# A change to a kernel

A Trainium2 kernel in raw Bass. Each change is traced through the code before it is run; then its result is given, and at the end why.

## The inputs

From the reference program:

~~~python
D_MODEL = 1024
BATCH = 1
SEQ = 256
DEPTH = 1
POOL_WIDTH = D_MODEL // 2
POOL_WINDOWS = (2, 4, 8, 16)
N_POOL_GROUPS = 4
POOL_GROUP = POOL_WIDTH // N_POOL_GROUPS
HEAD_DIM = 64
N_Q_HEADS = (D_MODEL // 2) // HEAD_DIM
N_KV_HEADS = N_Q_HEADS // 4
Q_PER_KV = N_Q_HEADS // N_KV_HEADS
ATTN_WIDTH = N_Q_HEADS * HEAD_DIM
KV_WIDTH = N_KV_HEADS * HEAD_DIM
WINDOW = 128
BLOCK = 128
N_BUCKETS = 32
MAX_DISTANCE = 128
N_EXPERTS = 32
TOP_K = 4
D_FF = D_MODEL
SWIGLU_LIMIT = 7.0
SWIGLU_ALPHA = 1.702
RMS_EPS = 1e-5
IN_WIDTH = POOL_WIDTH + ATTN_WIDTH + 2 * KV_WIDTH + 2 * D_MODEL
SPLITS = (POOL_WIDTH,
          POOL_WIDTH + ATTN_WIDTH,
          POOL_WIDTH + ATTN_WIDTH + KV_WIDTH,
          POOL_WIDTH + ATTN_WIDTH + 2 * KV_WIDTH,
          POOL_WIDTH + ATTN_WIDTH + 2 * KV_WIDTH + D_MODEL)
kernel_name = "hybrid_pool_swa_sink_moe"
_drawn_inputs = setup_inputs
def setup_inputs(seed: int = 0) -> dict:
    key = jax.random.key(seed)
    ks = jax.random.split(key, 20)
    f32 = jnp.float32
    n = lambda k, shape, s: jax.random.normal(k, shape, f32) * s
    return {
        "x": n(ks[0], (BATCH, SEQ, D_MODEL), 1.0),
        "norm1_g": 1.0 + n(ks[1], (DEPTH, D_MODEL), 0.02),
        "w_in": n(ks[2], (DEPTH, D_MODEL, IN_WIDTH), D_MODEL ** -0.5),
        "pool_w": n(ks[3], (DEPTH, N_POOL_GROUPS, POOL_GROUP, POOL_GROUP), POOL_GROUP ** -0.5),
        "pool_scale": 1.0 + n(ks[4], (DEPTH, POOL_WIDTH), 0.02),
        "w_pool_proj": n(ks[5], (DEPTH, POOL_WIDTH, D_MODEL), POOL_WIDTH ** -0.5),
        "sinks": n(ks[6], (DEPTH, N_Q_HEADS), 1.0),
        "w_attn_proj": n(ks[7], (DEPTH, ATTN_WIDTH, D_MODEL), ATTN_WIDTH ** -0.5),
        "w_out": n(ks[8], (DEPTH, D_MODEL, D_MODEL), D_MODEL ** -0.5),
        "norm2_g": 1.0 + n(ks[9], (DEPTH, D_MODEL), 0.02),
        "w_router": n(ks[10], (DEPTH, D_MODEL, N_EXPERTS), D_MODEL ** -0.5),
        "b_router": n(ks[11], (DEPTH, N_EXPERTS), 0.01),
        "w_up": n(ks[12], (DEPTH, N_EXPERTS, D_MODEL, 2 * D_FF), D_MODEL ** -0.5),
        "b_up": n(ks[13], (DEPTH, N_EXPERTS, 2 * D_FF), 0.01),
        "w_down": n(ks[14], (DEPTH, N_EXPERTS, D_FF, D_MODEL), D_FF ** -0.5),
        "b_down": n(ks[15], (DEPTH, N_EXPERTS, D_MODEL), 0.01),
        "rel_bias": n(ks[16], (N_BUCKETS, N_Q_HEADS), 0.5),
        "final_g": 1.0 + n(ks[17], (D_MODEL,), 0.02),
    }
def setup_inputs(seed=0):
    import zlib
    import numpy as np
    out = dict(_drawn_inputs(seed))
    spreads = {}
    factors = {'sinks': 2.829, 'b_up': 8.0, 'b_down': 8.0, 'final_g': 2.871}
    for name, (base, spread) in spreads.items():
        noise = np.random.default_rng([zlib.crc32(name.encode()), seed]).standard_normal(out[name].shape)
        drawn = base * np.exp(spread * noise) if base else spread * noise
        out[name] = __import__('jax').numpy.asarray(drawn.astype(out[name].dtype))
    for name, factor in factors.items():
        out[name] = (out[name] * factor).astype(out[name].dtype)
    return out
~~~

## The kernel

This version passes the check below. Parts that the changes do not touch are left out, as marked.

~~~python
import math
from contextlib import ExitStack
import numpy as np
import concourse.bass as bass
from concourse import mybir
F32 = mybir.dt.float32
I32 = mybir.dt.int32
ALU = mybir.AluOpType
ACT = mybir.ActivationFunctionType
AX = mybir.AxisListType
P = 128
D = 1024
SEQ = 256
TT = SEQ // P
KD = D // P
POOL_WIDTH = 512
POOL_WINDOWS = (2, 4, 8, 16)
NG = len(POOL_WINDOWS)
PAD = max(POOL_WINDOWS)
HEADS, KV_HEADS, HD = 8, 2, 64
ATTN_WIDTH = HEADS * HD
KW = ATTN_WIDTH // P
WINDOW = 128
N_BUCKETS, MAX_DISTANCE = 32, 128
MASKED = -1e30
E, TOP_K = 32, 4
LIMIT, ALPHA, EPS = 7.0, 1.702, 1e-5
SLOTS = P // 2
PASSES = E // 2
ROUNDS = SEQ // SLOTS - 1
LISTED = 16
NJ, CH = 4, 512
CF = CH // 2
UNRANKED = 1024.0
R = 10
SLOT = KD * CH
LANDED = 32
C_U, C_KV, C_Q, C_GP, W_POOL, C_GPA, W_ATTN, C_GA, C_GA2, W_OUT0, W_OUT1 = range(11)
MIXER_LOADS = 11
W_IN_LOAD = [C_U, C_Q, C_KV, C_GP, C_GPA, C_GA, C_GA2]
GATE_POOL_AT = POOL_WIDTH + ATTN_WIDTH + 2 * KV_HEADS * HD
GATE_ATTN_AT = GATE_POOL_AT + D
LOADS = 12
UP_LOADS = 2 * NJ
UNROLL = 5
ALL_LOADS = MIXER_LOADS + PASSES * LOADS
UNITS = ([("vectors", "dve"), ("bias_rows", "dve")]
         + [(f"xT{m}", "dve") for m in range(4)]
         + [("u0", "dve"), ("u1", "dve"), ("kv", "dve"), ("q0", "act"), ("q1", "act")]
         + [("pool0", "act"), ("pool1", "act")]
         + [(f"scores1_{i}", "dve") for i in range(4)] + [(f"scores0_{i}", "dve") for i in range(2)]
         + [(f"gate_pool{c}", "dve") for c in range(KD - 1)]
         + [(f"probsT{i}", "act" if i % 2 else "dve") for i in range(6)]
         + [(f"gate_pool{KD - 1}", "dve"), ("attn0", "dve"), ("attn1", "dve")]
         + [(f"gate_attn{c}", "dve") for c in range(KD)]
         + [("out0", "dve"), ("out1", "dve"), ("out2", "dve"), ("x1T0", "dve"), ("x1T1", "dve"), ("logits0", "dve")]
         + [("x1T2", "dve"), ("out3", "dve"), ("x1T3", "dve"), ("logits1", "dve"), ("ranks", "dve"), ("served", "dve")])
UNIT = {name: n for n, (name, _) in enumerate(UNITS)}
def t5_bucket(dist):
    max_exact = N_BUCKETS // 2
    d = np.maximum(dist, 1).astype(np.float32)
    large = max_exact + (np.log(d / max_exact) / math.log(MAX_DISTANCE / max_exact)
                         * (N_BUCKETS - max_exact)).astype(np.int32)
    large = np.minimum(large, N_BUCKETS - 1)
    return np.where(dist < max_exact, dist, large).astype(np.int32)
def bucket_map():
    dist = 2 * WINDOW - 1 - np.arange(3 * WINDOW)
    inside = (dist >= 0) & (dist < WINDOW)
    rows = np.zeros((N_BUCKETS + 1, 3 * WINDOW), np.float32)
    rows[t5_bucket(np.clip(dist, 0, None))[inside], np.flatnonzero(inside)] = 1.0
    rows[N_BUCKETS, ~inside] = MASKED
    return rows
def hybrid_block_kernel(nc, x, norm1_g, w_in, pool_w, pool_scale, w_pool_proj, sinks, w_attn_proj,
                        w_out, norm2_g, w_router, b_router, w_up, b_up, w_down, b_down, rel_bias,
                        final_g, buckets, out):
    x_d = x.rearrange("b (t p) d -> (b t) p d", p=P)
    out_d = out.rearrange("b (t p) d -> (b t) p d", p=P)
    w_in_d, w_up_d, w_down_d = w_in[0], w_up[0], w_down[0]
    b_up_d = b_up[0].rearrange("e (j n) -> (e j) n", n=CH)
    b_down_d = b_down[0].rearrange("e (j n) -> (e j) n", n=CF)
    skew = nc.dram_tensor("skew", [P, HEADS, 3 * WINDOW], F32, kind="Internal").ap()
    with ExitStack() as ctx:
        def sb(name, shape, dt=F32):
            return ctx.enter_context(nc.sbuf_tensor(name, shape, dt))
        def sem(name):
            return ctx.enter_context(nc.semaphore(name))
        ring = sb("ring", [P, R, SLOT])
        bank = [ctx.enter_context(nc.psum_tensor(f"bank{i}", [P, CH], F32)) for i in range(8)]
        acc = sb("acc", [P, TT, D])
        h_buf = sb("h_buf", [P, 2 * D])
        hT = h_buf[:, :].rearrange("p (k t) -> p k t", k=KD)
        x1r = h_buf[:, :].rearrange("p (t d) -> p t d", t=TT)
        m_buf = sb("m_buf", [P, 2 * D])
        xr = m_buf[:, :].rearrange("p (t d) -> p t d", t=TT)
        mixedT = m_buf[:, :].rearrange("p (k t) -> p k t", k=KD)
        hid = m_buf[:, 0:D]
        hidT = m_buf[:, D:2 * D].rearrange("p (k s) -> p k s", k=KD)
        u_buf = sb("u_buf", [P, NG * (PAD + SEQ)])
        uT = u_buf[:, :].rearrange("p (g t) -> p g t", g=NG)
        pooledT = u_buf[:, 0:NG * SEQ].rearrange("p (g t) -> p g t", g=NG)
        pick = u_buf[:, 0:2 * P].rearrange("p (t s) -> p t s", t=TT)
        spread = u_buf[:, 2 * P:4 * P].rearrange("p (t s) -> p t s", t=TT)
        spreadT = u_buf[:, 4 * P:6 * P]
        extra = u_buf[:, 6 * P:6 * P + 320]
        logits = u_buf[:, D:D + TT * E].rearrange("p (t e) -> p t e", t=TT)
        z_buf = sb("z_buf", [P, D])
        zT = z_buf[:, :].rearrange("p (g t) -> p g t", g=NG)
        attnT = z_buf[:, :].rearrange("p (k t) -> p k t", k=KW)
        xgT = z_buf[:, :].rearrange("p (k s) -> p k s", k=KD)
        vectors = z_buf[0:2 * KD + KW, 0:P]
        x1T = [b[:, 0:D].rearrange("p (k t) -> p k t", k=KD) for b in (u_buf, z_buf)]
        y = sb("y", [P, D])
        swi = sb("swi", [P, 3 * CF])
        glu, lin, sig = (swi[:, n * CF:(n + 1) * CF] for n in range(3))
        bmap = swi[0:N_BUCKETS + 1, 0:3 * WINDOW]
        route = swi[:, 0:6 * TT * E].rearrange("p (n t e) -> p n t e", n=6, t=TT)
        above, equal, count_eq, chosen, expd, dist_max = (route[:, n] for n in range(6))
        pw_buf = sb("pw_buf", [P, NG * P])
        pwt = pw_buf[:, :].rearrange("p (g d) -> p g d", g=NG)
        bup = pw_buf[:, 0:CH]
        row_buf = sb("row_buf", [P, NJ * P])
        ones, before = row_buf[:, 0:P], row_buf[:, P:2 * P]
# ... lines 123 to 127 left out
        rt_buf = sb("rt_buf", [P, KD * E])
        w_rt = rt_buf[:, :].rearrange("p (k e) -> p k e", k=KD)
        bdn = rt_buf[:, 0:CF]
        b_rt = sb("b_rt", [P, E])
        small = sb("small", [P, 128])
        vecT = small[:, 0:2 * KD + KW]
        g1, g2, psc = vecT[:, 0:KD], vecT[:, KD:2 * KD], vecT[:, 2 * KD:2 * KD + KW]
        ss, std, rstd = (small[:, 20 + 2 * n:22 + 2 * n] for n in range(3))
        eps, warm = small[:, 26:27], small[:, 27:28]
        snk = small[:, 28:36]
        inv_cnt = sb("inv_cnt", [P, NG, PAD])
        head = sb("head", [P, NG, PAD])
        stat = sb("stat", [P, 5, 2, HEADS])
        rank = sb("rank", [P, TT, E])
        gate = sb("gate", [P, TT, E])
# ... lines 143 to 146 left out
        gsum, ginv = small[:, 40:42], small[:, 42:44]
        rel = small[0:N_BUCKETS + 1, 44:44 + HEADS]
        fourths = small[:, 52:52 + TT * TOP_K].rearrange("p (t k) -> p t k", t=TT)
        ss_half = small[:, 60:60 + 2 * TT].rearrange("p (t h) -> p t h", t=TT)
        x_pair = sb("x_pair", [P, LISTED], I32)
        x_off = sb("x_off", [P, LISTED])
        n_extra = sb("n_extra", [P, 1], I32)
        bias_row = y[0:HEADS, 0:3 * WINDOW]
        scores1 = ring[:, 7, 0:2048].rearrange("p (h k) -> p h k", h=HEADS)
        scores0 = ring[:, 7, 2048:3072].rearrange("p (h k) -> p h k", h=HEADS)
        band = ring[:, 8, 0:2048].rearrange("p (h k) -> p h k", h=HEADS)
        qT = ring[:, 8, 2048:3072].rearrange("p (k t) -> p k t", k=KW)
        kT = ring[:, 8, 3072:3584].rearrange("p (k t) -> p k t", k=KV_HEADS)
        vv = ring[:, 8, 3584:3840].rearrange("p (t d) -> p t d", t=TT)
        probsT1 = ring[:, 9, 0:2048].rearrange("p (h k q) -> p h k q", h=HEADS, k=2)
        probsT0 = ring[:, 9, 2048:3072].rearrange("p (h q) -> p h q", h=HEADS)
        sums = [ring[:, 9, n * 1088:(n + 1) * 1088].rearrange("p (g t) -> p g t", g=NG) for n in range(2)]
        result = x1r
# ... lines 165 to 168 left out
        vec_loaded, bias_in_loaded = sem("vec_loaded"), sem("bias_in_loaded")
        pw_loaded, sinks_loaded, router_loaded = sem("pw_loaded"), sem("sinks_loaded"), sem("router_loaded")
        bup_loaded, bdn_loaded, fin_loaded = sem("bup_loaded"), sem("bdn_loaded"), sem("fin_loaded")
        skew_written, band_loaded, stored = sem("skew_written"), sem("band_loaded"), sem("stored")
        consts = sem("consts")
        unit_done = sem("unit_done")
# ... lines 175 to 201 left out
        def emptied_at(name):
            n = UNIT[name]
            by = UNITS[n][1]
            return emptied[by], sum(b == by for _, b in UNITS[:n + 1])
        def load_at(n):
            return full[n % R], LANDED * (n // R + 1)
        up_banks, down_banks, turn_banks, scatter_banks = bank[0:2], bank[2:4], bank[4:6], bank[6:8]
        block = ctx.enter_context(nc.Block())
        @block.sync
        def _(sp):
            def load_w_in(n, c):
                wide = min(CH, w_in_d.shape[1] - c * CH)
                sp.dma_start(ring[:, n % R, 0:KD * wide].rearrange("p (k n) -> p k n", k=KD),
                             w_in_d[:, c * CH:c * CH + wide].rearrange("(k p) n -> p k n", p=P)).then_inc(full[n % R], LANDED)
            def load_rows(n, src):
                sp.dma_start(ring[:, n % R, :].rearrange("p (k n) -> p k n", n=D),
                             src.rearrange("(k p) n -> p k n", p=P)).then_inc(full[n % R], LANDED)
            def load_expert(slot, load, expert):
                dst = ring[:, slot, :]
                if load < UP_LOADS:
                    cols, half = slice(load // 2 * CH, (load // 2 + 1) * CH), slice(load % 2 * CH, (load % 2 + 1) * CH)
                    for e in range(2):
                        src = w_up_d[bass.ds(expert + e, 1), half, cols].rearrange("e (k p) n -> p (e k) n", p=P)
                        sp.dma_start(dst[:, e * SLOT // 2:(e + 1) * SLOT // 2].rearrange("p (k n) -> p k n", n=CH),
                                     src).then_inc(full[slot], LANDED // 2)
                else:
                    m = load - UP_LOADS
                    src = w_down_d[bass.ds(expert, 2), m * CF:(m + 1) * CF, :].rearrange("e (p k) n -> p e (k n)", p=P)
                    dst = dst.rearrange("p (e n) -> p e n", e=2)
                    if load < LOADS - 1:
                        sp.dma_start(dst, src).then_inc(full[slot], LANDED)
                    else:
                        sp.dma_start(dst[:, :, 0:D], src[:, :, 0:D]).then_inc(even_landed, 16)
                        sp.dma_start(dst[:, :, D:2 * D], src[:, :, D:2 * D]).then_inc(full[slot], LANDED)
            for t in range(TT):
                sp.dma_start(acc[:, t, :], x_d[t]).then_inc(x_loaded[t], 16)
# ... lines 238 to 244 left out
            load_rows(W_ATTN, w_attn_proj[0])
            sp.wait_ge(unit_done, UNIT["pool1"] + 1)
            sp.dma_start(bup, b_up_d).then_inc(bup_loaded, 16)
            sp.wait_ge(unit_done, UNIT["attn1"] + 1)
            load_w_in(C_GA, W_IN_LOAD.index(C_GA))
            load_w_in(C_GA2, W_IN_LOAD.index(C_GA2))
# ... lines 251 to 254 left out
            for load in range(LOADS):
                if load < R:
                    sp.wait_ge(unit_done, UNIT[last_use[load]] + 1)
                else:
                    sp.wait_ge(up_done, load - R + 1)
                load_expert((MIXER_LOADS + load) % R, load, 0)
            def wait_freed(g, load):
                back, g0 = load - R, 0
                if back < 0:
                    back, g0 = back + LOADS, -1
                if back < UP_LOADS:
                    sp.wait_ge(up_done, UP_LOADS * (g + g0) + (back + 1))
                else:
                    sp.wait_ge(down_done, 4 * (g + g0) + (back - UP_LOADS + 1))
            with sp.Fori(0, (PASSES - 1) // UNROLL) as i:
                for q in range(UNROLL):
# ... lines 271 to 274 left out
            sp.wait_ge(extra_ready, 1)
            extras = sp.value_load(n_extra[0:1, 0:1], min_val=0, max_val=LISTED)
            with sp.If(extras > 0):
                with sp.Fori(0, extras) as t:
                    pair = sp.value_load(x_pair[0:1, bass.ds(t, 1)], min_val=0, max_val=PASSES - 1)
                    for load in range(LOADS):
                        if load < R:
                            sp.wait_ge(down_done, (t + PASSES) * 4)
                        else:
                            sp.wait_ge(up_done, (t + PASSES) * UP_LOADS + (load - R + 1))
                        load_expert((ALL_LOADS + load - LOADS) % R, load, pair * 2)
            with sp.Else():
                pass
            sp.wait_ge(up_done, (extras + PASSES) * UP_LOADS - (UP_LOADS - 3))
            sp.dma_start(fin_g, final_g.partition_broadcast(P)).then_inc(fin_loaded, 16)
            sp.wait_ge(result_ready, 1)
            sp.dma_start(out_d[0], result[:, 0, :]).then_inc(stored, 16)
            for n in range(2):
                sp.wait_ge(result_ready, n + 2)
                sp.dma_start(out_d[1][:, n * CH:(n + 1) * CH], result[:, 1, n * CH:(n + 1) * CH]).then_inc(stored, 16)
            sp.wait_ge(stored, 16 * 3)
        @block.gpsimd
        def _(pool):
            nc.gpsimd.memset(rel[N_BUCKETS:N_BUCKETS + 1, :], 1.0).then_inc(consts, 1)
            pool.wait_ge(consts, 1)
            nc.gpsimd.memset(ident[:, :], 0.0).then_inc(consts, 1)
            nc.gpsimd.memset(eps, EPS).then_inc(consts, 1)
            pool.wait_ge(consts, 2)
            nc.gpsimd.affine_select(out=ident[:, :], in_=ident[:, :], compare_op=ALU.not_equal, fill=1.0,
                                    base=0, pattern=[[-1, P]], channel_multiplier=1).then_inc(consts, 1)
            nc.gpsimd.memset(uT[:, :, 0:PAD], 0.0).then_inc(consts, 1)
            for s in sums:
                nc.gpsimd.memset(s[:, :, 0:PAD], 0.0).then_inc(consts, 1)
            nc.gpsimd.memset(ones, 1.0).then_inc(consts, 1)
            nc.gpsimd.iota(ids_i, pattern=[[1, SLOTS]], base=0, channel_multiplier=0).then_inc(consts, 1)
            pool.wait_ge(consts, 8)
            nc.gpsimd.affine_select(out=before, in_=ones, compare_op=ALU.is_gt, fill=0.0,
                                    base=0, pattern=[[1, P]], channel_multiplier=-1).then_inc(consts, 1)
            pool.wait_ge(*emptied_at("bias_rows"))
            src = bias_row.unsqueeze(1).broadcast_to([HEADS, P, 3 * WINDOW])
            nc.gpsimd.dma_start(skew.rearrange("p h i -> h p i"), src).then_inc(skew_written, 16)
            src = uT
            for step in range(NG):
                if step == 0:
                    pool.wait_ge(*emptied_at("u1"))
                else:
                    pool.wait_ge(summed, step)
                dst, far = sums[step % 2], 1 << step
                nc.gpsimd.tensor_tensor(dst[:, step:NG, PAD:], src[:, step:NG, PAD:],
                                        src[:, step:NG, PAD - far:PAD + SEQ - far], ALU.add).then_inc(summed, 1)
                src = dst
            pool.wait_ge(skew_written, 16)
            pitch = HEADS * 3 * WINDOW
            back = bass.AP(skew.tensor, WINDOW - 1, [[pitch - 1, P], [3 * WINDOW, HEADS], [1, 2 * WINDOW]])
            nc.gpsimd.dma_start(band, back).then_inc(band_loaded, 16)
        @block.scalar
        def _(act):
            act.dma_start(rel[0:N_BUCKETS, :], rel_bias).then_inc(bias_in_loaded, 16)
            act.dma_start(bmap, buckets).then_inc(bias_in_loaded, 16)
            act.dma_start(pwt, pool_w[0].rearrange("g c d -> c g d")).then_inc(pw_loaded, 16)
            act.dma_start(snk, sinks[0].partition_broadcast(P)).then_inc(sinks_loaded, 16)
            act.dma_start(w_rt, w_router[0].rearrange("(k p) e -> p k e", p=P)).then_inc(router_loaded, 16)
            act.dma_start(b_rt[:, :], b_router[0].partition_broadcast(P)).then_inc(router_loaded, 16)
            steps = [0]
            def link(ins):
                steps[0] += 1
                ins.then_inc(act_step, 1)
                act.wait_ge(act_step, steps[0])
            act.wait_ge(consts, 3)
            for t in range(TT):
                act.wait_ge(x_loaded[t], 16)
                link(nc.scalar.activation(xr[:, t, :], acc[:, t, :], ACT.Square, accum_out=ss[:, t:t + 1]))
                nc.scalar.activation(std[:, t:t + 1], ss[:, t:t + 1], ACT.Sqrt, bias=eps,
                                     scale=1.0 / D).then_inc(std_ready, 1)
            for i in range(2):
                act.wait_ge(unit_done, UNIT[f"q{i}"] + 1)
                nc.scalar.mul(qT[:, 2 * i:2 * i + 2, :].rearrange("p k t -> p (k t)"), bank[UNIT[f"q{i}"] % 8][:, :],
                              HD ** -0.5).then_inc(emptied["act"], 1)
            for i in range(2):
                act.wait_ge(unit_done, UNIT[f"pool{i}"] + 1)
                for g in (2 * i, 2 * i + 1):
                    ins = nc.scalar.activation(pooledT[:, g, :], bank[UNIT[f"pool{i}"] % 8][:, (g % 2) * SEQ:(g % 2 + 1) * SEQ],
                                               ACT.Copy, scale=psc[:, g:g + 1])
                ins.then_inc(emptied["act"], 1)
            act.wait_ge(negmax_ready, 1)
            for b, s in enumerate((scores0, scores1)):
                for h in range(HEADS):
                    nc.scalar.activation(s[:, h, :], s[:, h, :], ACT.Exp, bias=stat[:, 1, b, h:h + 1],
                                         accum_out=stat[:, 3, b, h:h + 1])
            nc.scalar.activation(stat[:, 2], stat[:, 2], ACT.Exp).then_inc(exp_ready, 1)
            gates = [f"gate_pool{c}" for c in range(KD)] + [f"gate_attn{c}" for c in range(KD)]
            def gate_sigmoid(n):
                u = UNIT[gates[n]]
                act.wait_ge(unit_done, u + 1)
                if n >= 2:
                    act.wait_ge(*emptied_at(gates[n - 2]))
                nc.scalar.activation(swi[:, (n % 2) * CF:(n % 2 + 1) * CF], bank[u % 8][:, 0:SEQ],
                                     ACT.Sigmoid).then_inc(sig_ready, 1)
            for c in range(KD - 1):
                gate_sigmoid(c)
            for i in range(1, 6, 2):
                u = UNIT[f"probsT{i}"]
                act.wait_ge(unit_done, u + 1)
                dst = probsT1[:, 2 * i:2 * i + 2] if i < 4 else probsT0[:, 4 * (i - 4):4 * (i - 4) + 4]
                dst = dst.rearrange("p h k q -> p (h k q)") if i < 4 else dst.rearrange("p h q -> p (h q)")
                nc.scalar.copy(dst, bank[u % 8][:, :]).then_inc(emptied["act"], 1)
            for c in range(KD - 1, 2 * KD):
                gate_sigmoid(c)
            link(nc.scalar.activation(warm, eps, ACT.Sqrt))
            for t in range(TT):
                act.wait_ge(*emptied_at(f"out{2 * t + 1}"))
                link(nc.scalar.activation(x1r[:, t, :], acc[:, t, :], ACT.Square, accum_out=ss[:, t:t + 1]))
                nc.scalar.activation(std[:, t:t + 1], ss[:, t:t + 1], ACT.Sqrt, bias=eps,
                                     scale=1.0 / D).then_inc(std_ready, 1)
                act.wait_ge(rstd_ready, TT + t + 1)
                nc.scalar.activation(x1r[:, t, :], acc[:, t, :], ACT.Copy, scale=rstd[:, t:t + 1]).then_inc(x1r_ready, 1)
            link(nc.scalar.activation(warm, eps, ACT.Exp))
            act.wait_ge(unit_done, UNIT["logits1"] + 1)
            act.dma_start(bdn, b_down_d).then_inc(bdn_loaded, 16)
            act.wait_ge(centred, 1)
            nc.scalar.activation(expd, dist_max, ACT.Exp).then_inc(expd_ready, 1)
            link(nc.scalar.activation(warm, eps, ACT.Sigmoid))
            def copy_spreadT(g):
                act.wait_ge(spreadT_done, g + 1)
                nc.scalar.copy(spreadT, up_banks[0][:, 0:SEQ]).then_inc(spreadT_copied, 1)
            def copy_hidT(g, j):
                act.wait_ge(hidT_done, g * NJ + (j + 1))
                nc.scalar.copy(hidT[:, 2 * j:2 * j + 2, :].rearrange("p k s -> p (k s)"),
                               turn_banks[j % 2][:, 0:2 * P]).then_inc(hidT_copied, 1)
            def act_pass(g):
                for j in range(NJ):
                    act.wait_ge(glu_ready, g * NJ + (j + 1))
                    nc.scalar.activation(sig, glu, ACT.Sigmoid, scale=ALPHA).then_inc(sigmoid_ready, 1)
                    if j >= 1:
                        copy_hidT(g, j - 1)
                copy_hidT(g, NJ - 1)
                act.wait_ge(down0_done, g + 1)
                nc.scalar.copy(y[:, 0:CH], down_banks[0][:, :]).then_inc(y0_copied, 1)
# ... lines 413 to 423 left out
            with act.Else():
                pass
            link(nc.scalar.activation(warm, eps, ACT.Sqrt))
            for t in range(TT):
                for n in range(2):
# ... lines 429 to 431 left out
                    if n == 0:
                        link(nc.scalar.activation(late_bias[:, t:t + 1], ss_half[:, t, 0:1], ACT.Identity, bias=eps,
                                                  scale=1.0 / D))
                nc.scalar.activation(std[:, t:t + 1], ss_half[:, t, 1:2], ACT.Sqrt, bias=late_bias[:, t:t + 1],
                                     scale=1.0 / D).then_inc(std_ready, 1)
        @block.tensor
        def _(pe):
            def begin(name):
                n = UNIT[name]
                if n >= 8:
                    pe.wait_ge(*emptied_at(UNITS[n - 8][0]))
                return bank[n % 8]
            pe.wait_ge(vec_loaded, 48)
            pe.wait_ge(consts, 4)
            b = begin("vectors")
            nc.tensor.transpose(b[:, 0:2 * KD + KW], vectors, ident[0:2 * KD + KW, 0:2 * KD + KW]).then_inc(unit_done, 1)
            pe.wait_ge(bias_in_loaded, 32)
            b = begin("bias_rows")
            nc.tensor.matmul(b[0:HEADS, 0:3 * WINDOW], rel, bmap, start=True, stop=True).then_inc(unit_done, 1)
            for m in range(4):
                b = begin(f"xT{m}")
                for k in (2 * m, 2 * m + 1):
                    for t in range(TT):
                        if m == 0 and k == 0:
                            pe.wait_ge(xr_ready, t + 1)
                        ins = nc.tensor.transpose(b[:, (k % 2) * SEQ + t * P:(k % 2) * SEQ + (t + 1) * P],
                                                  xr[:, t, k * P:(k + 1) * P], ident[:, :])
                ins.then_inc(unit_done, 1)
            def chunk(n, wide=CH):
                return ring[:, n % R, 0:KD * wide].rearrange("p (k n) -> p k n", k=KD)
            def project(dst, w, c, rhs, kn):
                for k in range(kn):
                    ins = nc.tensor.matmul(dst, w[:, k, c * P:(c + 1) * P], rhs[:, k, :], start=(k == 0), stop=(k == kn - 1))
                return ins
            pe.wait_ge(*load_at(C_U))
# ... lines 467 to 475 left out
            for t in range(TT):
                for k in range(KD):
                    ins = nc.tensor.matmul(b[:, SEQ + t * P:SEQ + (t + 1) * P], hT[:, k, t * P:(t + 1) * P],
                                           chunk(C_KV)[:, k, P:2 * P], start=(k == 0), stop=(k == KD - 1))
            ins.then_inc(unit_done, 1)
            pe.wait_ge(*load_at(C_Q))
            for i in range(2):
# ... lines 483 to 485 left out
                ins.then_inc(unit_done, 1)
            pe.wait_ge(pw_loaded, 16)
            pe.wait_ge(z_ready, 1)
            for i in range(2):
# ... lines 490 to 495 left out
            for blk, keys, groups in ((1, 2 * WINDOW, ((0, 1, 2, 3), (4, 5, 6, 7))), (0, WINDOW, (tuple(range(8)),))):
                for n, hs in enumerate(groups):
                    bs = [begin(f"scores{blk}_{2 * n + odd}") for odd in range(2)]
                    for at, h in enumerate(hs):
# ... lines 500 to 503 left out
                        if at >= len(hs) - 2:
                            ins.then_inc(unit_done, 1)
            def gated(kind, at, w_load, rhs, channels, rhs_ready):
                for c in channels:
                    n = W_IN_LOAD[(at + c * P) // CH]
                    pe.wait_ge(*load_at(n))
                    wide = CH if n != C_GA2 else CH // 2
                    b = begin(f"{kind}{c}")
                    project(b[:, 0:SEQ], chunk(n, wide), (at + c * P) % CH // P, hT, KD)
                    if c == 0:
                        pe.wait_ge(*load_at(w_load))
                        pe.wait_ge(*emptied_at(rhs_ready))
                    w = ring[:, w_load % R, :].rearrange("p (k n) -> p k n", n=D)
                    project(b[:, SEQ:2 * SEQ], w, c, rhs, KW).then_inc(unit_done, 1)
# ... lines 518 to 546 left out
            def out_unit(q):
                t, n = q // 2, q % 2
                b = begin(f"out{q}")
                for k in range(KD):
                    if q == 0:
                        pe.wait_ge(mixed_ready, k + 1)
                    w = ring[:, (W_OUT0 + k // 4) % R, :].rearrange("p (k n) -> p k n", n=D)
                    ins = nc.tensor.matmul(b[:, :], mixedT[:, k, t * P:(t + 1) * P], w[:, k % 4, n * CH:(n + 1) * CH],
                                           start=(k == 0), stop=(k == KD - 1))
                ins.then_inc(unit_done, 1)
            def turn_x1(t, half):
                pe.wait_ge(*emptied_at(f"out{2 * t + half}"))
                b = begin(f"x1T{2 * t + half}")
                for k in range(4):
                    ins = nc.tensor.transpose(b[:, k * P:(k + 1) * P],
                                              acc[:, t, (4 * half + k) * P:(4 * half + k + 1) * P], ident[:, :])
                ins.then_inc(unit_done, 1)
            def logits_part(b, t, half):
                pe.wait_ge(*emptied_at(f"x1T{2 * t + half}"))
                for k in range(4 * half, 4 * half + 4):
                    ins = nc.tensor.matmul(b[:, 0:E], x1T[t][:, k, :], w_rt[:, k, :], start=(k == 0), stop=(k == KD - 1))
                return ins
            pe.wait_ge(*load_at(W_OUT0))
            pe.wait_ge(*load_at(W_OUT1))
            pe.wait_ge(router_loaded, 32)
            for q in range(3):
                out_unit(q)
# ... lines 574 to 589 left out
            pe.wait_ge(chosen_ready, TT)
            nc.tensor.matmul(b[:, E:2 * E], before, chosen[:, 1, :], start=False, stop=True).then_inc(unit_done, 1)
            b = begin("served")
            nc.tensor.matmul(b[:, 0:E], ones, chosen[:, 0, :], start=True, stop=False)
            nc.tensor.matmul(b[:, 0:E], ones, chosen[:, 1, :], start=False, stop=True).then_inc(unit_done, 1)
            def gather(g, half):
                pe.wait_ge(pick_ready, g + 1)
                for k in range(4 * half, 4 * half + 4):
                    for t in range(TT):
                        ins = nc.tensor.matmul(turn_banks[k // 4][:, (k % 4) * P:(k % 4 + 1) * P], x1r[:, t, k * P:(k + 1) * P],
                                               pick[:, t, :], start=(t == 0), stop=(t == TT - 1))
                    if k % 4 == 3:
                        ins.then_inc(gather_done, 1)
            def turn_spread(g):
                pe.wait_ge(spread_ready, g + 1)
                for t in range(TT):
                    ins = nc.tensor.transpose(up_banks[0][:, t * P:(t + 1) * P], spread[:, t, :], ident[:, :])
                ins.then_inc(spreadT_done, 1)
            def turn_hid(g, j):
                pe.wait_ge(hid_ready, g * NJ + (j + 1))
                if j >= 2:
                    pe.wait_ge(hidT_copied, g * NJ + (j - 1))
                for c in range(2):
                    ins = nc.tensor.transpose(turn_banks[j % 2][:, c * P:(c + 1) * P],
                                              hid[:, j * CF + c:(j + 1) * CF:2], ident[:, :])
                ins.then_inc(hidT_done, 1)
            def pe_pass(g, slot_load, last_slot, following):
                def up_bias(j):
                    nc.tensor.matmul(up_banks[j % 2][:, :], rows[:, j].rearrange("p e s -> p (e s)"), bup, start=True,
                                     stop=False, skip_group_check=True)
# ... lines 620 to 681 left out
            def main_slot(i, q):
                def slot_load(load):
                    n = MIXER_LOADS + q * LOADS + load
                    pe.wait_ge(full[n % R], i * (LANDED * UNROLL * LOADS // R) + LANDED * (n // R + 1))
                    return ring[:, n % R, :]
                return slot_load
            def last_slot(q):
                return ring[:, (MIXER_LOADS + (q + 1) * LOADS - 1) % R, :]
# ... lines 690 to 698 left out
                    def slot_load(load):
                        slot = extra_slots[load]
                        landed = len(range(slot, ALL_LOADS, R))
                        pe.wait_ge(full[slot], t * (LANDED * extra_slots.count(slot))
                                   + LANDED * (landed + extra_slots[:load + 1].count(slot)))
                        return ring[:, slot, :]
# ... lines 705 to 710 left out
        def _(dve):
            steps = [0]
            def link(ins):
                steps[0] += 1
                ins.then_inc(dve_step, 1)
                dve.wait_ge(dve_step, steps[0])
            def unit(name):
                dve.wait_ge(unit_done, UNIT[name] + 1)
                return bank[UNIT[name] % 8]
            def empties(ins):
                ins.then_inc(emptied["dve"], 1)
            def invert_std(t, first):
                dve.wait_ge(std_ready, first + t + 1)
                nc.vector.reciprocal(rstd[:, t:t + 1], std[:, t:t + 1]).then_inc(rstd_ready, 1)
            b = unit("vectors")
            empties(nc.vector.tensor_copy(vecT, b[:, 0:2 * KD + KW]))
            b = unit("bias_rows")
            empties(nc.vector.tensor_copy(bias_row, b[0:HEADS, 0:3 * WINDOW]))
            dve.wait_ge(consts, 9)
            link(nc.vector.tensor_copy(ids0[:, :], ids_i))
# ... lines 731 to 741 left out
            for m in range(4):
                b = unit(f"xT{m}")
                empties(nc.vector.tensor_tensor(hT[:, 2 * m:2 * m + 2, :], b[:, :].rearrange("p (k t) -> p k t", k=2),
                                                g1[:, 2 * m:2 * m + 2].unsqueeze(2).broadcast_to([P, 2, SEQ]), ALU.mult))
            dve.wait_ge(consts, 7)
            for i in range(2):
                b = unit(f"u{i}")
                empties(nc.vector.tensor_copy(uT[:, 2 * i:2 * i + 2, PAD:], b[:, :].rearrange("p (g t) -> p g t", g=2)))
            b = unit("kv")
            for kv in range(KV_HEADS):
                for half in range(2):
                    nc.vector.tensor_copy(kT[half * HD:(half + 1) * HD, kv, :], b[kv * HD:(kv + 1) * HD, 0:SEQ])
            empties(nc.vector.tensor_copy(vv.rearrange("p t d -> p (t d)"), b[:, SEQ:2 * SEQ]))
            dve.wait_ge(summed, NG)
            dve.wait_ge(*emptied_at("u1"))
# ... lines 757 to 760 left out
            nc.vector.tensor_tensor(zT[:, :, 0:PAD], head[:, :, :], uT[:, :, PAD:2 * PAD], ALU.subtract).then_inc(z_ready, 1)
            dve.wait_ge(band_loaded, 16)
            for n in range(4):
                b = unit(f"scores1_{n}")
                h0 = 4 * (n // 2) + n % 2
                empties(nc.vector.tensor_tensor(scores1[:, h0:h0 + 3:2, :], b[:, :].rearrange("p (h k) -> p h k", h=2),
                                                band[:, h0:h0 + 3:2, :], ALU.add))
            for n in range(2):
                b = unit(f"scores0_{n}")
                empties(nc.vector.tensor_tensor(scores0[:, n:HEADS:2, :], b[:, :].rearrange("p (h k) -> p h k", h=4),
                                                band[:, n:HEADS:2, WINDOW:], ALU.add))
            dve.wait_ge(sinks_loaded, 16)
            dve.wait_ge(*emptied_at("scores0_1"))
            nc.vector.tensor_reduce(stat[:, 0, 0, :], scores0, AX.X, ALU.max)
            link(nc.vector.tensor_reduce(stat[:, 0, 1, :], scores1, AX.X, ALU.max))
            sink2 = snk.unsqueeze(1).broadcast_to([P, 2, HEADS])
            link(nc.vector.tensor_tensor(stat[:, 0], stat[:, 0], sink2, ALU.max))
            nc.vector.tensor_tensor(stat[:, 2], sink2, stat[:, 0], ALU.subtract)
            nc.vector.tensor_scalar(stat[:, 1], stat[:, 0], -1.0, None, ALU.mult).then_inc(negmax_ready, 1)
            dve.wait_ge(exp_ready, 1)
            link(nc.vector.tensor_tensor(stat[:, 3], stat[:, 3], stat[:, 2], ALU.add))
            link(nc.vector.reciprocal(stat[:, 4], stat[:, 3]))
            nc.vector.tensor_tensor(scores0, scores0, stat[:, 4, 0, :].unsqueeze(2).broadcast_to([P, HEADS, WINDOW]), ALU.mult)
            nc.vector.tensor_tensor(scores1, scores1, stat[:, 4, 1, :].unsqueeze(2).broadcast_to([P, HEADS, 2 * WINDOW]),
                                    ALU.mult).then_inc(probs_ready, 1)
            def gated(kind, c, n):
                b = unit(f"{kind}{c}")
                dve.wait_ge(sig_ready, n + 1)
                s = swi[:, (n % 2) * CF:(n % 2 + 1) * CF]
                if kind == "gate_pool":
                    empties(nc.vector.tensor_tensor(mixedT[:, c, :], s, b[:, SEQ:2 * SEQ], ALU.mult))
                else:
                    if c >= 1:
                        dve.wait_ge(mixed_ready, c)
                    empties(nc.vector.tensor_tensor(swi[:, 2 * CF:3 * CF], s, b[:, SEQ:2 * SEQ], ALU.mult))
                    dve.wait_ge(*emptied_at(f"{kind}{c}"))
                    nc.vector.tensor_tensor(mixedT[:, c, :], mixedT[:, c, :], swi[:, 2 * CF:3 * CF], ALU.add).then_inc(mixed_ready, 1)
            for c in range(KD - 1):
                gated("gate_pool", c, c)
            for i in range(0, 6, 2):
                b = unit(f"probsT{i}")
                dst = probsT1[:, 2 * i:2 * i + 2] if i < 4 else probsT0[:, 4 * (i - 4):4 * (i - 4) + 4]
                dst = dst.rearrange("p h k q -> p (h k q)") if i < 4 else dst.rearrange("p h q -> p (h q)")
                empties(nc.vector.tensor_copy(dst, b[:, :]))
            gated("gate_pool", KD - 1, KD - 1)
            for i in range(2):
                b = unit(f"attn{i}")
                empties(nc.vector.tensor_copy(attnT[:, 2 * i:2 * i + 2, :].rearrange("p k t -> p (k t)"), b[:, :]))
            for c in range(KD):
                gated("gate_attn", c, KD + c)
            def add_out(q):
                t, n = q // 2, q % 2
                b = unit(f"out{q}")
                empties(nc.vector.tensor_tensor(acc[:, t, n * CH:(n + 1) * CH], acc[:, t, n * CH:(n + 1) * CH], b[:, :], ALU.add))
            def copy_x1T(t, half):
                b = unit(f"x1T{2 * t + half}")
                empties(nc.vector.tensor_tensor(x1T[t][:, 4 * half:4 * half + 4, :], b[:, :].rearrange("p (k t) -> p k t", k=4),
                                                g2[:, 4 * half:4 * half + 4].unsqueeze(2).broadcast_to([P, 4, P]), ALU.mult))
            def choose(t):
                invert_std(t, TT)
                dve.wait_ge(rstd_ready, TT + t + 1)
                b = unit(f"logits{t}")
                empties(nc.vector.scalar_tensor_tensor(logits[:, t, :], b[:, 0:E], rstd[:, t:t + 1], b_rt[:, :], ALU.mult, ALU.add))
                dve.wait_ge(*emptied_at(f"logits{t}"))
                link(nc.vector.max(top[:, t, :], logits[:, t, :]))
                fourth = top[:, t, TOP_K - 1:TOP_K]
                nc.vector.tensor_tensor(fourths[:, t, :], top[:, t, 0:TOP_K], fourth.broadcast_to([P, TOP_K]), ALU.is_equal)
                nc.vector.tensor_tensor(above[:, t, :], logits[:, t, :], fourth.broadcast_to([P, E]), ALU.is_gt)
                link(nc.vector.tensor_tensor(equal[:, t, :], logits[:, t, :], fourth.broadcast_to([P, E]), ALU.is_equal))
                nc.vector.tensor_reduce(more[:, t:t + 1], fourths[:, t, :], AX.X, ALU.add)
                link(nc.vector.tensor_tensor_scan(count_eq[:, t, :], ones[:, 0:E], equal[:, t, :], 0.0, ALU.mult, ALU.add))
                link(nc.vector.scalar_tensor_tensor(equal[:, t, :], count_eq[:, t, :], more[:, t:t + 1], equal[:, t, :],
                                                    ALU.is_le, ALU.mult))
                nc.vector.tensor_tensor(chosen[:, t, :], above[:, t, :], equal[:, t, :], ALU.add).then_inc(chosen_ready, 1)
            dve.wait_ge(router_loaded, 32)
            dve.wait_ge(consts, 9)
            for q in range(3):
                add_out(q)
            for half in range(2):
                copy_x1T(0, half)
            choose(0)
            copy_x1T(1, 0)
            add_out(3)
            copy_x1T(1, 1)
            choose(1)
            nc.vector.tensor_tensor(dist_max, logits, top[:, :, 0:1].broadcast_to([P, TT, E]), ALU.subtract).then_inc(centred, 1)
            dve.wait_ge(chosen_ready, TT)
            b = unit("ranks")
            empties(nc.vector.scalar_tensor_tensor(rank[:, :, :].rearrange("p t e -> p (t e)"), chosen.rearrange("p t e -> p (t e)"),
                                                   -UNRANKED, b[:, 0:2 * E], ALU.mult, ALU.add))
            dve.wait_ge(*emptied_at("ranks"))
            pick4 = pick.rearrange("p t (e s) -> p t e s", e=2)
            spread4 = spread.rearrange("p t (e s) -> p t e s", e=2)
            def build_pick(pair):
                ids4 = ids[:, :].unsqueeze(1).unsqueeze(1).broadcast_to([P, TT, 2, SLOTS])
                two = bass.ds(pair * 2, 2)
                nc.vector.tensor_tensor(pick4, ids4, rank[:, :, two].unsqueeze(3).broadcast_to([P, TT, 2, SLOTS]),
                                        ALU.is_equal).then_inc(pick_ready, 1)
            def build_spread(g, pair):
                two = bass.ds(pair * 2, 2)
                dve.wait_ge(pick_ready, g + 1)
                nc.vector.tensor_tensor(spread4, pick4, gate[:, :, two].unsqueeze(3).broadcast_to([P, TT, 2, SLOTS]),
                                        ALU.mult).then_inc(spread_ready, 1)
            def build_rows(pair):
                for e in range(2):
                    ins = nc.vector.tensor_copy(
                        rows[:, :, e, :], ident[:, bass.ds(pair * 8 + 4 * e, NJ)].unsqueeze(2).broadcast_to([P, NJ, SLOTS]))
                ins.then_inc(rows_ready, 1)
            def copy_xg(g, n):
                dve.wait_ge(gather_done, g * 2 + (n + 1))
                nc.vector.tensor_tensor(xgT[:, 4 * n:4 * n + 4, :], turn_banks[n][:, :].rearrange("p (k s) -> p k s", k=4),
                                        g2[:, 4 * n:4 * n + 4].unsqueeze(2).broadcast_to([P, 4, P]), ALU.mult).then_inc(xg_copied, 1)
            def add(q):
                t, n = q // 2, q % 2
                nc.vector.tensor_tensor(acc[:, t, n * CH:(n + 1) * CH], acc[:, t, n * CH:(n + 1) * CH],
                                        scatter_banks[q % 2][:, :], ALU.add).then_inc(added, 1)
# ... lines 877 to 901 left out
            build_pick(0)
            empties(nc.vector.tensor_copy(served[:, :], unit("served")[:, 0:E]))
            dve.wait_ge(expd_ready, 1)
            link(nc.vector.tensor_tensor(expd, expd, chosen, ALU.mult))
            link(nc.vector.tensor_reduce(gsum, expd, AX.X, ALU.add))
            link(nc.vector.reciprocal(ginv, gsum))
            nc.vector.tensor_tensor(gate[:, :, :], expd, ginv.unsqueeze(2).broadcast_to([P, TT, E]), ALU.mult).then_inc(gates_ready, 1)
            dve.wait_ge(gates_ready, 1)
            build_spread(0, 0)
# ... lines 911 to 939 left out
            with dve.If(extras > 0):
                with dve.Fori(0, extras) as t:
                    pair = dve.value_load(x_pair[0:1, bass.ds(t, 1)], min_val=0, max_val=PASSES - 1)
                    nc.vector.tensor_scalar(ids[:, :], ids0[:, :], x_off[:, bass.ds(t, 1)], None, ALU.add).then_inc(ids_ready, 1)
                    dve.wait_ge(ids_ready, t + 1)
                    build_pick(pair)
# ... lines 946 to 958 left out
_INS = ["x", "norm1_g", "w_in", "pool_w", "pool_scale", "w_pool_proj", "sinks", "w_attn_proj", "w_out", "norm2_g",
        "w_router", "b_router", "w_up", "b_up", "w_down", "b_down", "rel_bias", "final_g"]
def kernel(**inputs):
# ... lines 962 to 965 left out
    for name in _INS:
        a = np.ascontiguousarray(inputs[name])
        arrays[f"in_{name}"] = a
        args.append(nc.dram_tensor(f"in_{name}", a.shape, mybir.dt.from_np(a.dtype), kind="ExternalInput").ap())
    arrays["in_buckets"] = bucket_map()
    args.append(nc.dram_tensor("in_buckets", arrays["in_buckets"].shape, F32, kind="ExternalInput").ap())
    out = nc.dram_tensor("out", (1, SEQ, D), F32, kind="ExternalOutput").ap()
# ... lines 973 to 976 left out
~~~

## The check

Each version is built for the chip and then run in the instruction-level simulator with its race detector on. The run must end, and the outputs must be finite and agree with the reference within bounds. A version can fail by a data race, a semaphore race, a deadlock, NaN or inf, wrong values, a read of memory that it has not written, or a refusal by the build. The simulator fills memory that was never written with NaN and refuses most reads of bytes that still belong to an earlier tile.

## Change 1, to the kernel above

~~~diff
--- before.py
+++ after.py
@@ -78,7 +78,7 @@
     w_in_d, w_up_d, w_down_d = w_in[0], w_up[0], w_down[0]
     b_up_d = b_up[0].rearrange("e (j n) -> (e j) n", n=CH)
     b_down_d = b_down[0].rearrange("e (j n) -> (e j) n", n=CF)
-    skew = nc.dram_tensor("skew", [P, HEADS, 3 * WINDOW], F32, kind="Internal").ap()
+    skew = nc.dram_tensor("skew", [HEADS, 3 * WINDOW], F32, kind="Internal").ap()
     with ExitStack() as ctx:
         def sb(name, shape, dt=F32):
             return ctx.enter_context(nc.sbuf_tensor(name, shape, dt))
@@ -311,8 +311,10 @@
             nc.gpsimd.affine_select(out=before, in_=ones, compare_op=ALU.is_gt, fill=0.0,
                                     base=0, pattern=[[1, P]], channel_multiplier=-1).then_inc(consts, 1)
             pool.wait_ge(*emptied_at("bias_rows"))
-            src = bias_row.unsqueeze(1).broadcast_to([HEADS, P, 3 * WINDOW])
-            nc.gpsimd.dma_start(skew.rearrange("p h i -> h p i"), src).then_inc(skew_written, 16)
+            nc.gpsimd.dma_start(skew, bias_row).then_inc(skew_written, 16)
+            pool.wait_ge(skew_written, 16)
+            back = bass.AP(skew.tensor, WINDOW - 1, [[-1, P], [3 * WINDOW, HEADS], [1, 2 * WINDOW]])
+            nc.gpsimd.dma_start(band, back).then_inc(band_loaded, 16)
             src = uT
             for step in range(NG):
                 if step == 0:
@@ -323,29 +325,26 @@
                 nc.gpsimd.tensor_tensor(dst[:, step:NG, PAD:], src[:, step:NG, PAD:],
                                         src[:, step:NG, PAD - far:PAD + SEQ - far], ALU.add).then_inc(summed, 1)
                 src = dst
-            pool.wait_ge(skew_written, 16)
-            pitch = HEADS * 3 * WINDOW
-            back = bass.AP(skew.tensor, WINDOW - 1, [[pitch - 1, P], [3 * WINDOW, HEADS], [1, 2 * WINDOW]])
-            nc.gpsimd.dma_start(band, back).then_inc(band_loaded, 16)
         @block.scalar
         def _(act):
             act.dma_start(rel[0:N_BUCKETS, :], rel_bias).then_inc(bias_in_loaded, 16)
             act.dma_start(bmap, buckets).then_inc(bias_in_loaded, 16)
-            act.dma_start(pwt, pool_w[0].rearrange("g c d -> c g d")).then_inc(pw_loaded, 16)
-            act.dma_start(snk, sinks[0].partition_broadcast(P)).then_inc(sinks_loaded, 16)
-            act.dma_start(w_rt, w_router[0].rearrange("(k p) e -> p k e", p=P)).then_inc(router_loaded, 16)
-            act.dma_start(b_rt[:, :], b_router[0].partition_broadcast(P)).then_inc(router_loaded, 16)
             steps = [0]
             def link(ins):
                 steps[0] += 1
                 ins.then_inc(act_step, 1)
                 act.wait_ge(act_step, steps[0])
             act.wait_ge(consts, 3)
+            link(nc.scalar.activation(warm, eps, ACT.Sqrt))
             for t in range(TT):
                 act.wait_ge(x_loaded[t], 16)
                 link(nc.scalar.activation(xr[:, t, :], acc[:, t, :], ACT.Square, accum_out=ss[:, t:t + 1]))
                 nc.scalar.activation(std[:, t:t + 1], ss[:, t:t + 1], ACT.Sqrt, bias=eps,
                                      scale=1.0 / D).then_inc(std_ready, 1)
+            act.dma_start(pwt, pool_w[0].rearrange("g c d -> c g d")).then_inc(pw_loaded, 16)
+            act.dma_start(snk, sinks[0].partition_broadcast(P)).then_inc(sinks_loaded, 16)
+            act.dma_start(w_rt, w_router[0].rearrange("(k p) e -> p k e", p=P)).then_inc(router_loaded, 16)
+            act.dma_start(b_rt[:, :], b_router[0].partition_broadcast(P)).then_inc(router_loaded, 16)
             for i in range(2):
                 act.wait_ge(unit_done, UNIT[f"q{i}"] + 1)
                 nc.scalar.mul(qT[:, 2 * i:2 * i + 2, :].rearrange("p k t -> p (k t)"), bank[UNIT[f"q{i}"] % 8][:, :],
~~~

### Trace

1. The diff in order.
   - `skew` shrinks from [P, HEADS, 384] to [HEADS, 384] in DRAM.
   - Pool: the replicated write becomes `dma_start(skew, bias_row)`. The wait on `skew_written` and the `band` load move ahead of the four `summed` adds, and the read pattern's first step becomes -1.
   - Pool tail: the old wait, `pitch` and load go.
   - Scalar: four DMAs (`pwt`, `snk`, `w_rt`, `b_rt`) move behind the first Square/Sqrt loop, and a linked Sqrt into `warm` is added.

2. Does the new write cover what is read? `bias_row` is `y[0:8, 0:384]`, and `skew` is [8, 384]: 3072 fp32 on each side, same dtype, partition in dim 0. All of the DRAM tensor is written. The DVE copy that fills `bias_row` is the second `dve` emptying, and `pool.wait_ge(*emptied_at("bias_rows"))` asks for 2. The source is complete.

3. Are the read addresses right?
   - Old address: 127 + p*3071 + h*384 + j, which is row p, head h, column 127 - p + j.
   - New address: 127 - p + h*384 + j, so head h, column 127 - p + j. Every old row p was the same copy, so the values match.
   - p=0, h=0: 127..382. p=64, h=3: 63+1152 = 1215..1470. p=127, h=0: 0..255.
   - The largest is p=0, h=7: 127+2688+255 = 3070, below 3072; the smallest is 0. Columns stay within 0..382 of one head.
   - Nothing is out of bounds.

4. Is the pattern legal? The -1 step is on the DRAM side. The destination `band` has 128 partitions in dim 0 and later steps inside the partition. The last dim is contiguous, 1 KiB runs, 1024 in all. A source may repeat addresses, as the Trainium skill's DMA page says; only a destination may not. For a negative DRAM step in a DMA the Trainium skill does not say anything, so some doubt about the builder remains.

5. Is the DRAM read ordered behind the write? Both DMAs go out on the Pool queue, and the DMA page says a shared queue does not order them, only the full completion count. `pool.wait_ge(skew_written, 16)` stands between them, and 16 is the sole increment. That orders the bytes.

6. Does the earlier `band` load strike something in ring slot 8? `band` is columns 0:2048. `qT` begins at 2048, `kT` at 3072, `vv` at 3584. The mixer load that uses slot 8 is index 8, `C_GA2`, issued after `unit_done` reaches `attn1`. That unit follows the scores, whose DVE adds wait on `band_loaded`. The `sums` live in slot 9. Scalar and DVE writes of `qT`, `kT` and `vv` use disjoint bytes. Lines 238 to 244 are left out, but the printed load numbering gives slot 8 no earlier use.

7. Can Pool now block? It stalls on `skew_written` before the adds. That DMA needs only `bias_row`, which needs `rel`, `bmap`, `ident` and the PE; all `consts` increments (10) are issued before the stall. DVE reaches `summed` >= 4 afterwards; the emptying of `u1` comes before that wait. No cycle. A later overwrite of `y` still lies behind the completed DMA, through `band_loaded`.

8. The added activation reads `eps` and writes `warm`, column 27. The first three `consts` increments are the `rel`, `ident` and `eps` memsets. Could `affine_select` be one of the three? It sits behind `eps` in Pool order and behind a wait for 2. Cores may overlap, but an instruction completes only when all eight have signalled, and each core finishes `eps` before starting the select; so `eps` is complete at 3. `warm` overlaps neither `ss`, `std` nor `snk`. `link` waits for `act_step` 1, and the following Squares wait for 2 and 3, since the counter is shared. Later `warm` writes are linked too.

9. The moved DMAs: do readers still wait, and does anything they feed block Scalar? PE waits `pw_loaded` 16 and `router_loaded` 32; DVE waits `sinks_loaded` 16 and `router_loaded` 32. Before issuing them Scalar waits only for `consts` 3 and `x_loaded`, whose loads SP issues first. Neither depends on those weights. The loads still precede Scalar's wait for `q0`.

10. Is there an overwrite hazard from the delay? `bup` shares `pw_buf` with `pwt`, but SP waits for `pool1`, after PE's `pw_loaded` wait. `bdn` shares `rt_buf` with `w_rt`, and Scalar loads it after `logits1`, after the router wait. `snk` is columns 28:36 of `small`, disjoint from `vecT`, `rel` and the statistics. `bmap` and `rel` keep their place and their count of 32.

11. Weighing: values, bounds, counts and reuse all close. The riskiest new access is the backwards read of the small `skew`; its order is closed by `pool.wait_ge(skew_written, 16)` and its range by 0..3070. What remains is whether the builder and simulator take a -1 DRAM step. The forecast is a pass.

Verdict before the run: it passes the check (chance of passing: 82 in 100).

### Result

The version was refused by the build.

~~~text
ValueError: I-1070: neuron-cc cannot compile the DMA traced at kernel.py:317. Its source access pattern on skew is [[-1, 128], [384, 8], [1, 256]] ([step, count] in elements, after Bass reshaped it to match the other side), starting at element 127. Dim 0 has a step of -1, and only a later dim may step backwards through DRAM. Issue one DMA for each step of dim 0, or copy in forward order and reorder afterwards (a matmul with a flipped identity reverses the partitions of finite values).
  line 973, in kernel: r = run_bass_kernel_spmd(nc, [arrays], core_ids=[0])
~~~

## Trying a fix

The message refuses the DMA at line 317, the load of `band`: its source on `skew` is [[-1, 128], [384, 8], [1, 256]] from element 127, and dim 0 may not step backwards through DRAM. The change set this off in the new `back`: the old first step was `pitch - 1` = 3071, positive because each partition had its own copy; with one copy left, only -1 remains. Step 4 of the trace left that doubt open; the addresses of step 3 hold. With the layout of `band` unchanged, a repair that keeps the small `skew` must give partition p the 8 runs from 127 - p without a negative dim 0. One DMA per partition does so with the layout and the DVE adds unchanged; restoring copies would undo the change. The DVE wait must then count all 128 loads: 2048.

~~~diff
--- before.py
+++ after.py
@@ -314,6 +314,7 @@
             nc.gpsimd.dma_start(skew, bias_row).then_inc(skew_written, 16)
             pool.wait_ge(skew_written, 16)
-            back = bass.AP(skew.tensor, WINDOW - 1, [[-1, P], [3 * WINDOW, HEADS], [1, 2 * WINDOW]])
-            nc.gpsimd.dma_start(band, back).then_inc(band_loaded, 16)
+            for p in range(P):
+                back = bass.AP(skew.tensor, WINDOW - 1 - p, [[HEADS * 3 * WINDOW, 1], [3 * WINDOW, HEADS], [1, 2 * WINDOW]])
+                nc.gpsimd.dma_start(band[p:p + 1], back).then_inc(band_loaded, 16)
             src = uT
             for step in range(NG):
@@ -759,5 +760,5 @@
             link(ins)
             nc.vector.tensor_tensor(zT[:, :, 0:PAD], head[:, :, :], uT[:, :, PAD:2 * PAD], ALU.subtract).then_inc(z_ready, 1)
-            dve.wait_ge(band_loaded, 16)
+            dve.wait_ge(band_loaded, 16 * P)
             for n in range(4):
                 b = unit(f"scores1_{n}")
~~~

Each load has one partition, starts at 127 - p and steps only forward, so the refused pattern is gone; offsets stay within 0 to 3070. The loads write disjoint partitions, and DVE waits for the full 2048, so no partial count releases it. New risks are a semaphore count of 2048, 128 loads queued from Pool, and a wait for 16 in an unprinted line. None looks likely, so a pass is expected. Chance of passing: 83 in 100.

The patched version passed the check.

The run confirms that 128 one-partition loads and a wait for `16 * P` satisfy the build and the simulator; it was not run on a chip. The patch cures the fault for the check and keeps the small `skew`. It gives up the single `band` load: Pool now issues 128 of them before the first `summed` add. The forecast's worry about an unprinted wait for 16 was a guess at left-out lines. No other printed line needs mending.

## Why change 1 failed

The build's message supplies the rule: in a DMA's DRAM pattern a later dim may step backwards, and dim 0 may not. It concerns the sign of the step in dim 0, so addresses that stay in range do not help.

On a chip. The build refuses this version, so no program exists and nothing reaches a chip.

The trace in hindsight. Step 4 reached the right operand. It noted "The -1 step is on the DRAM side" and left "some doubt" about the builder. Step 11 named that doubt again and still forecast a pass. What went unchecked was whether dim 0 of a DMA's DRAM pattern may be negative at all.

The printed diff showed the warning sign: the first step went from `pitch - 1` to -1, in the dim that pairs with the 128 partitions of `band`. The exact rule appears only in the message, so code alone gives the suspicion and knowledge of the builder gives the verdict.

Step 9 says Scalar waits only for `consts` and `x_loaded` before the moved DMAs. It also waits on `act_step` through `link`, three times by then, which does no harm. The addresses of step 3 and the ordering of step 5 hold on recount, and the patched version relies on both.

To carry over. When a change rewrites the DRAM pattern of a DMA, recompute the sign of the step in dim 0; shrinking a replicated buffer that is read along a diagonal is one way to turn it negative. The build refuses a backward step there even when every address is in range; its message allows one in a later dim.
